# A change to a kernel

A Trainium2 kernel in raw Bass. Each change is traced through the code before it is run; then its result is given, and at the end why.

## The inputs

From the reference program:

~~~python
D_MODEL = 1024
BATCH = 1
SEQ = 256
DEPTH = 1
CHUNK = 64
SSM_INNER = 1024
SSM_HEAD_DIM = 64
SSM_HEADS = SSM_INNER // SSM_HEAD_DIM
SSM_GROUPS = 2
SSM_STATE = 128
SSM_CONV = 4
SSM_CONV_DIM = SSM_INNER + 2 * SSM_GROUPS * SSM_STATE
LRU_WIDTH = 1024
LRU_BLOCKS = 16
LRU_BLOCK = LRU_WIDTH // LRU_BLOCKS
LRU_CONV = 4
LRU_C = 8.0
FFN_DIM = 3072
FFN_CONV = 3
N_BRANCHES = 2
RMS_EPS = 1e-6
IN_SPLITS = (
    SSM_INNER,
    SSM_INNER + SSM_CONV_DIM,
    SSM_INNER + SSM_CONV_DIM + SSM_HEADS,
    SSM_INNER + SSM_CONV_DIM + SSM_HEADS + LRU_WIDTH,
    SSM_INNER + SSM_CONV_DIM + SSM_HEADS + 2 * LRU_WIDTH,
)
N_IN = SSM_INNER + SSM_CONV_DIM + SSM_HEADS + 2 * LRU_WIDTH + N_BRANCHES * D_MODEL
N_BRANCH = 4
BRANCH_W = D_MODEL // 2
DN_HEADS = 4
DN_DK = BRANCH_W // DN_HEADS
DN_DV = BRANCH_W // DN_HEADS
DN_CHUNK = 64
CONV_W = 4
GM_GROUPS = 4
GM_CH = BRANCH_W // GM_GROUPS
GM_CHUNK = 128
SW_HEADS = 8
SW_KV_HEADS = 2
SW_HD = BRANCH_W // SW_HEADS
def setup_inputs(seed=0):
    out = dict(first_inputs(seed))
    for name, value in second_inputs(seed + 1).items():
        if name != "x":
            out[name + "_2"] = value
    return out
def setup_inputs(seed=0):
    import zlib
    import numpy as np
    out = dict(_drawn_inputs(seed))
    spreads = {}
    factors = {'lru_br': 27.634,
     'lru_bi': 8.0,
     'gate_b': 7.344,
     'ffn_conv_b': 2.719,
     'norm_mem_2': 8.0,
     'gm_norm_2': 15.675,
     'sinks_2': 42.408,
     'a_log_2': 4.158,
     'dt_bias_2': 3.186,
     'dn_norm_2': 8.0,
     'spatial_b_2': 8.0}
    for name, (base, spread) in spreads.items():
        noise = np.random.default_rng([zlib.crc32(name.encode()), seed]).standard_normal(out[name].shape)
        drawn = base * np.exp(spread * noise) if base else spread * noise
        out[name] = __import__('jax').numpy.asarray(drawn.astype(out[name].dtype))
    for name, factor in factors.items():
        out[name] = (out[name] * factor).astype(out[name].dtype)
    return out
~~~

## The kernel

This version passes the check below. Parts that the changes do not touch are left out, as marked.

~~~python
from contextlib import ExitStack
import numpy as np
import concourse.bass as bass
from concourse import mybir
F = mybir.dt.float32
R = mybir.dt.float32r
BF = mybir.dt.bfloat16
I32 = mybir.dt.int32
ALU = mybir.AluOpType
ACT = mybir.ActivationFunctionType
AX = mybir.AxisListType
MUL, ADD, SUB, MAX, MIN = ALU.mult, ALU.add, ALU.subtract, ALU.max, ALU.min
P = 128
# ... lines 14 to 25 left out
def stream_list():
# ... lines 27 to 75 left out
    for n in ORDER:
        for half in range(2):
            for i in range(2):
                s.append((f"gt{n}_{half}_{i}", "moving", ("w_in_2", i, rng(GT + 1024 * n + 512 * half, 512))))
            s.append((f"up{n}_{half}", "up", (n, half)))
# ... lines 81 to 87 left out
PAR = [("mixpre", 8), ("cw", 48), ("cb", 12), ("snorm", 8), ("dskip", 8), ("lcw", 32),
       ("lcb", 8), ("br", 8), ("bi", 8), ("lam", 8), ("gb", 16), ("fpre", 8),
       ("fcw", 144), ("fcb", 48), ("pre2", 8), ("mem2", 8), ("cw2", 48), ("dnn", 1),
       ("sb", 4), ("sinks", 8), ("dtb", 1), ("alog", 1), ("dtb2", 1), ("alog2", 1)]
# ... lines 92 to 97 left out
CON = [("ident", 128), ("ones", 128), ("strict", 128),
       ("b16", 128), ("b32", 128), ("b64", 128)]
# ... lines 100 to 105 left out
def constants():
    r, c = np.arange(P)[:, None], np.arange(P)[None, :]
    neg = lambda ok: np.where(ok, 0.0, NEG)
    out = {
        "ident": np.eye(P),
# ... lines 111 to 113 left out
        "strict": np.where(c > r, 1.0, 0.0),
        "b16": np.where(c // 16 == r // 16, 1.0, 0.0),
# ... lines 116 to 123 left out
    def now(self, *event):
        self.n += 1
        self.at[event] = self.n
        return self.sem, 1
    def of(self, *event):
        return self.sem, self.at.get(event, 1) if Tally.counting else self.at[event]
# ... lines 130 to 178 left out
    def cols(self, name, together=False, mid=None):
        assert FIRST[name] == self.q, (name, self.q)
        n = LAST[name] - FIRST[name] + 1
        for j in range(n):
            self.unit(NS - 1 - j if together else NS - 1)
            if mid is not None and j < n - 1:
                mid()
            if not together:
                self.tick()
def pair(name):
    return {"g": name[:5], "u": name[:5], "w": name.split("_")[0], "m": "mv", "v": name[:2]}[name[0]]
def bank_table():
    bank, n = {}, 0
    for name, _, _ in STREAM:
# ... lines 193 to 206 left out
        elif name[:2] in ("gt", "up", "vu", "vv", "vz"):
# ... lines 208 to 222 left out
    before, had = {}, {}
    for name, b in bank.items():
        before[name] = had.get(b)
# ... lines 226 to 255 left out
def build_program(nc, ws, par, con, masks, bd, rows, swt, xin, xtok, min_, post, decay, gates2, out):
    ctx = ExitStack()
    with ctx:
# ... lines 259 to 277 left out
        def cn(name, n=P):
            return conT[:, COFF[name]:COFF[name] + n]
        ident, ones = cn("ident"), cn("ones")
# ... lines 281 to 303 left out
        INCL = sb("incl", [P, P], BF)
# ... lines 305 to 345 left out
        DL, DLT = (bdT[:, 8 * i:8 * i + 8, :].rearrange("p (a h) e -> p a h e", a=2) for i in range(2))
        WK = [ar(kb, 2, 4, 128) for kb in (4, 8, 78, 82, 86)]
# ... lines 348 to 373 left out
        def dn_levels():
            d, dT, d2, d2T = WK[0], WK[1], WK[2], WK[3]
# ... lines 376 to 388 left out
        d_const, a_const, g_const = tally("const_dve"), tally("const_act"), tally("const_pool")
# ... lines 390 to 400 left out
        p_dn, a_dn, d_dn = tally("dn_pe"), tally("dn_act"), tally("dn_dve")
# ... lines 402 to 486 left out
        def pe_program(e):
# ... lines 488 to 494 left out
            def tr(o, i):
                return e.transpose(o, i, ident[0:i.shape[0], 0:i.shape[0]])
# ... lines 497 to 589 left out
            def spread(bank, at, c, first):
                for hf in range(2):
                    m = mm(PB[bank][:, at + 128 * hf:at + 128 * hf + 128], NW[:, 0, c + hf:c + hf + 1].to_broadcast([P, P]),
                           ident, first and hf == 0)
# ... lines 594 to 634 left out
                        e.wait_ge(*d_dt.of("cols"))
                    for q in (2 * t, 2 * t + 1):
                        o, dq = PB[yb][64 * (q % 2):64 * (q % 2) + 64, :], DEC[q % 8]
                        mm(o[:, 0:T], XDT[:, 0, q, :], dq[:, 0:T], True, False)
                        m = mm(o[:, 128:T], XDT[:, 1, q, :], dq[:, T:384], False, True)
                    m.then_inc(*p_ssd.now("y", t))
                for t in range(8):
                    yield from walk.until(T_HEAD + 2 * t + 4)
                    y_pair(t)
                yield from walk.until(53)
                e.wait_ge(*d_ssd.of("gsum", 1))
                for g in range(2):
                    m = column_sums(3, 2 * g, [SSQ[:, 4 * g + k, :] for k in range(2)], g == 0, g == 1)
                m.then_inc(*p_ssd.now("gsum"))
                yield from walk.until(55)
                e.wait_ge(*d_rs.of("ssd"))
                e.wait_ge(*d_ssd.of("cb", 1))
                for g in range(2):
                    m = spread(4, T * g, 2 * g, g == 0)
                m.then_inc(*p_ssd.now("grow"))
                yield
            def lru_lane():
                for k in range(8):
                    yield from walk.until(T_LRU[k])
                    e.wait_ge(*d_cv.of(f"lx{k // 2}"))
                    if k == 0:
                        e.wait_ge(s_bd, 16)
                        e.wait_ge(*d_cv.of("xbc2"))
                    else:
                        e.wait_ge(*a_lru.of("i", k - 1))
                    mm(PB[7][:, 0:T], bdT[:, k, :], XC[:, k, :])
                    mm(PB[7][:, T:512], bdT[:, 8 + k, :], XC[:, k, :]).then_inc(*p_lru.now(k))
                yield
            def rows_lane():
                yield from walk.until(155)
                e.wait_ge(*a_rw.of("kd"))
                for q in range(4):
                    for hf in range(2):
                        m = tr(PB[6][:, 8 * (2 * q + hf):8 * (2 * q + hf) + 8], r8[q][:, 128 * hf:128 * hf + 128])
                m.then_inc(*p_rw.now("cols"))
                yield
            def dn_lane():
                q_, k_, v_ = QKV[:, 0:4, :], QKV[:, 4:8, :], QKV[:, 8:12, :]
                def bank(name):
                    n = DN_AT[name]
                    if n >= 3 and DN_SEQ[n - 3][0] not in ("vt0", "vt1"):
                        e.wait_ge(*dn_emptied(DN_SEQ[n - 3][0]))
                    return PB[dn_bank(name)]
                def prods(name, hf, l, r):
                    ps = bank(name)
                    for h in range(4):
                        m = mm(ps[:, 128 * h:128 * h + 128], l[:, hf, h, :], r[:, hf, h, :])
                    m.then_inc(*p_dn.now(name))
                def turn(name, tiles):
                    ps = bank(name)
                    for h, t in enumerate(tiles):
                        m = tr(ps[:, 128 * h:128 * h + 128], t)
                    m.then_inc(*p_dn.now(name))
                for hf in range(2):
                    yield from walk.until(161 + hf)
                    e.wait_ge(*a_silu.of("dnq3"))
                    turn(f"kt{hf}", [k_[:, h, 128 * hf:128 * hf + 128] for h in range(4)])
                yield from walk.until(163)
                e.wait_ge(*a_dn.of("sq"))
                for h in range(4):
                    m = column_sums(dn_bank("nq"), 2 * h, [QSQ[:, h, :]], h == 0, h == 3)
                m.then_inc(*p_dn.now("nq"))
                for hf in range(2):
                    yield from walk.until(165 + 2 * hf)
                    e.wait_ge(*a_silu.of("dnq5"))
                    turn(f"vt{hf}", [v_[:, h, 128 * hf:128 * hf + 128] for h in range(4)])
                for h in range(4):
                    yield from walk.until(170 + 2 * h)
                    if h == 0:
                        e.wait_ge(*d_dn.of("vt1"))
                    elif h == 3:
                        e.wait_ge(*d_dn.of("at", 0, 1))
                    for hf in range(2):
                        sl = slice(128 * hf, 128 * hf + 128)
                        m = mm(two(3 + h % 3)[:, hf, :].rearrange("p (w e) -> p w e", w=2), k_[:, h, sl], QKV[:, h:h + 5:4, sl])
# ... lines 715 to 721 stand in the diff
                    m.then_inc(*p_dn.now(f"tl{hf}"))
                Q = WK[4]
                for level, d, dT, d2, d2T in dn_levels():
                    for hf in range(2):
                        yield from walk.until(180 + 3 * level + (hf if level < 2 else 0))
                        if level == 2 and hf == 1:
                            yield
                        if level == 0:
                            e.wait_ge(*d_dn.of("db", hf))
                            e.wait_ge(*d_dn.of("dtb", hf))
                        else:
                            e.wait_ge(*a_dn.of(f"sq{level - 1}{hf}t"))
                        prods(f"sq{level}{hf}n", hf, dT, d)
                        if level < 2:
                            yield
                            prods(f"sq{level}{hf}t", hf, d, dT)
                    yield from walk.until((182, 185, 187)[level])
                    for hf in range(2):
                        if hf:
                            yield
                        e.wait_ge(*a_dn.of(f"sq{level}{hf}n"))
                        e.wait_ge(*(d_dn.of("q0", hf) if level == 0 else d_dn.of(f"inv{level - 1}{hf}")))
                        prods(f"inv{level}{hf}", hf, d2, Q)
                for n, name in enumerate((32, 64)):
                    C, Mq, Y = WK[0], WK[2], WK[1]
                    yield from walk.until(188 + 3 * n)
                    for hf in range(2):
                        e.wait_ge(*d_dn.of(f"inv{(2, 32)[n]}{hf}"))
                        turn(f"qt{name}{hf}", [Q[:, hf, h, :] for h in range(4)])
                    yield from walk.until(189 + 3 * n)
                    for hf in range(2):
                        if hf:
                            yield
                        e.wait_ge(*d_dn.of("c", name, hf))
                        prods(f"cq{name}{hf}", hf, C, Q)
                    yield from walk.until(190 + 3 * n)
                    for hf in range(2):
                        if hf:
                            yield
                        e.wait_ge(*a_dn.of(f"cq{name}{hf}"))
                        prods(f"inv{name}{hf}", hf, Mq, Y)
                U, W_ = WK[0], WK[1]
                for hf in range(2):
                    yield from walk.until(194 + hf)
                    e.wait_ge(*d_dn.of("inv641"))
                    prods(f"u{hf}", hf, Q, VB)
                    yield
                    prods(f"w{hf}", hf, KBE, Q)
                S = WK[2][:, 0, :, :]
                for c in range(4):
                    hf, r = c // 2, slice(64 * (c % 2), 64 * (c % 2) + 64)
                    if c > 0:
                        yield from walk.until(197 + 2 * c)
                        e.wait_ge(*d_dn.of("s", c))
                        ps = bank(f"vn{c}")
                        for h in range(4):
                            m = mm(ps[r, 128 * h:128 * h + 128], W_[:, hf, h, r], S[:, h, :])
                        m.then_inc(*p_dn.now(f"vn{c}"))
                    yield from walk.until(198 + 2 * c)
                    e.wait_ge(*(d_dn.of(f"vn{c}") if c else a_dn.of("w1")))
                    if c < 3:
                        ps = bank(f"kv{c}")
                        for h in range(4):
                            m = mm(ps[:, 128 * h:128 * h + 128], KT[r, hf, h, :], U[r, hf, h, :])
                        m.then_inc(*p_dn.now(f"kv{c}"))
                        yield
                    ps = bank(f"o{c}")
                    for h in range(4):
                        o = ps[r, 128 * h:128 * h + 128]
                        if c > 0:
                            mm(o, QKV[:, h, 64 * c:64 * c + 64], S[:, h, :], h == 0, False)
                        m = mm(o, ET[r, hf, h, r], U[r, hf, h, :], c == 0 and h == 0, True)
                    m.then_inc(*p_dn.now(f"o{c}"))
                yield from walk.until(209)
                for i in range(2):
                    if i:
                        yield
                    e.wait_ge(*d_dn.of("on", 1))
                    turn(f"ot{i}", [ONT[:, n % 2, 2 * i + n // 2, :] for n in range(4)])
                yield
            def gm_xm_lane():
# ... lines 803 to 839 left out
                for gp in range(2):
# ... lines 841 to 844 left out
                    else:
                        e.wait_ge(*d_br.of(1, "low", 0))
# ... lines 847 to 1013 left out
            for at, n in enumerate(ORDER):
                yh, yl = BRB[at % 2]
                for hf in range(2):
# ... lines 1017 to 1025 left out
                    for j in range(2):
                        u = walk.unit()
                        split_ready(u)
                        if j == 0 and hf == 0 and n == 1:
                            e.wait_ge(*d_br.of(1, "low", 1))
# ... lines 1031 to 1033 left out
                        turned(f"up{n}_{hf}", u, 2 * j, yh, yl, j == 0, j == 1).then_inc(*unit.now(u))
# ... lines 1035 to 1039 left out
        def act_program(e):
# ... lines 1041 to 1197 left out
            def dn_lane():
# ... lines 1199 to 1227 left out
                for n, name in enumerate((32, 64)):
                    Mq, Y = WK[2], WK[1]
# ... lines 1230 to 1235 left out
                U, W_ = WK[0], WK[1]
# ... lines 1237 to 1301 left out
            def gates(i):
                walk.cols(f"g{i}", i == 0)
                chunk_done(f"g{i}")
                if i == 0:
                    e.wait_ge(*d_const.of("hb"))
# ... lines 1307 to 1310 left out
            def xbc_first(i):
# ... lines 1312 to 1318 left out
                if i == 0:
                    e.wait_ge(*g_const.of("masks"))
# ... lines 1321 to 1433 left out
            def split_branch(at, n):
# ... lines 1435 to 1437 left out
                else:
                    chunk_done(f"up{ORDER[at - 2]}_1")
# ... lines 1440 to 1453 left out
            for at, n in enumerate(ORDER):
                for hf in range(2):
# ... lines 1456 to 1477 left out
                    walk.cols(f"up{n}_{hf}")
# ... lines 1479 to 1488 left out
        def dve_program(e):
            def split(q):
                e.wait_ge(*hi.of(q))
                e.tensor_tensor(WL[q % NS][:, :], RAW[q % NR][:, :], WH[q % NS][:, :].bitcast(F), SUB).then_inc(*lo.now(q))
            walk = Walk(split)
            def tt(o, a, b, op):
                return e.tensor_tensor(o, a, b, op)
# ... lines 1496 to 1552 left out
            def h_parts(tag, f, x, w, bank):
                e.wait_ge(*p_norm.of(tag, "row"))
                for k in range(9):
                    if k < 8:
                        stt(f[:, k, :], x[:, k, :], pc(w, k), PB[bank][:, 0:T], MUL, MUL).then_inc(*d_f.now(tag, k))
                    if k % 2:
                        q = k - 1
                        e.wait_ge(*a_hh.of(tag, q))
                        tt(Hl[:, q, :], f[:, q, :], Hh[:, q, :].bitcast(F), SUB).then_inc(*d_hl.now(tag, q))
# ... lines 1562 to 1590 left out
            def token_norm(post, pre, q):
# ... lines 1592 to 1612 left out
                for k in range(8):
                    e.wait_ge(*a_hh.of(pre, k | 1))
                    stt(Hl[:, k, :], half(TURN_BANK[pre][k // 2], k % 2), pc(pre, k), Hh[:, k, :].bitcast(F), MUL, SUB).then_inc(*d_hl.now(pre, k))
# ... lines 1616 to 1654 left out
            def ssd_lane():
# ... lines 1656 to 1659 left out
                ts(dtr, dtr, pc("dtb")[0:16, :], ADD).then_inc(*d_dt.now("biased"))
# ... lines 1661 to 1669 left out
                tt(INCL[:, :], cn("strict"), ident, ADD).then_inc(*d_const.now("incl"))
                for g in range(2):
                    yield from walk.until(14 + g)
                    e.wait_ge(*p_ssd.of("cb", g))
                    if g == 0:
                        e.wait_ge(*d_const.of("incl"))
# ... lines 1676 to 1730 left out
            def lru_lane():
# ... lines 1732 to 1757 left out
                for q in range(4):
                    yield from walk.until(47 + q)
                    sl = slice(2 * q, 2 * q + 2)
                    e.wait_ge(*a_yb.of(q))
                    tt(YBl[:, sl, :], XC[:, sl, :], YBh[:, sl, :].bitcast(F), SUB).then_inc(*d_yb.now(q))
                yield
            def rows_lane():
                yield from walk.until(148)
                e.wait_ge(*a_rw.of("a"))
                ts(an2[0:8, :], an2[0:8, :], -1.0, MUL).then_inc(*d_rw.now("a"))
                e.wait_ge(*a_rw.of("beta"))
                ts(r8[1], half(BANK["dn_ba"], 0)[0:8, :], pc("dtb2")[0:8, :], ADD).then_inc(*d_ev.now("dn_ba"))
                ts(r8[0], r8[0], 0.5, MUL, 0.5, ADD).then_inc(*d_rw.now("beta"))
                e.wait_ge(*d_ev.of("dn_ba"))
                yield from softplus(d_rw, 148, r8[1], r8[1], [r8[2], r8[3], r8[4]], a_rw.of("exp"))
                ts(r8[2], r8[1], an2[0:8, :], MUL).then_inc(*d_rw.now("g"))
                e.wait_ge(*d_rw.last())
                e.wait_ge(*g_rw.of("keep"))
                e.tensor_tensor_scan(r8[1], r8[5], r8[2], 0.0, MUL, ADD).then_inc(*d_rw.now("gc"))
                yield from walk.until(153)
                g4 = ROW[0:8, 1, :].rearrange("p (c t) -> p c t", c=4)
                e.wait_ge(*d_rw.of("gc"))
                tt(ROW[0:8, 3, :].rearrange("p (c t) -> p c t", c=4), g4[:, :, 63:64].to_broadcast([8, 4, 64]), g4,
                   SUB).then_inc(*d_rw.now("kd"))
                yield from walk.until(155)
                e.wait_ge(*p_rw.of("cols"))
                e.tensor_copy(dc, PB[6][:, 0:64].rearrange("p (q a b) -> p q a b", q=4, a=2)).then_inc(*d_rw.now("dc"))
                e.wait_ge(*d_rw.of("dc"))
                ts(ngc, dc[:, 1, :, :], -1.0, MUL).then_inc(*d_rw.now("ngc"))
                tt(bge, dc[:, 0, :, 0:4], dc[:, 2, :, 4:8], MUL).then_inc(*d_rw.now("bge"))
                yield
            def dn_lane():
                v_of = dn_bank
                MASKS = {n: cn(n).unsqueeze(1).to_broadcast([P, 4, P]) for n in ("strict", "b16", "b32", "b64")}
                idb = ident.unsqueeze(1).to_broadcast([P, 4, P])
                Q = WK[4]
                def update(name, hf, op):
                    e.wait_ge(*p_dn.of(name))
                    tt(Q[:, hf, :, :], Q[:, hf, :, :], heads(v_of(name)), op).then_inc(*d_dn.now(name))
                def by_token(o, src, s):
                    return tt(o, src, s.unsqueeze(2).to_broadcast([P, 4, 128]), MUL)
                yield from walk.until(162)
                ts(HDNN, pc("dnn"), 0.5, MUL).then_inc(*d_dn.now("hdnn"))
                e.wait_ge(*d_rw.of("bge"))
                for hf in range(2):
                    e.wait_ge(*a_dn.of("ksq", hf))
                    by_token(KBE[:, hf, :, :], heads(v_of(f"kt{hf}")), bge[:, hf, :]).then_inc(*d_dn.now("kbe", hf))
                yield from walk.until(163)
                e.wait_ge(*p_dn.of("nq"))
                ts(QEPS.rearrange("p (f h) -> p f h", f=2), PB[v_of("nq")][:, 0:8].rearrange("p (h f) -> p f h", f=2),
                   128 * EPS, MUL, 128 * EPS * EPS, ADD).then_inc(*d_dn.now("nq"))
                ts(NW[:, 1, 0:8], KSUM, EPS, ADD).then_inc(*d_rs.now("dnk", "v"))
                newton("dnk", NW, 8)
                kr, kv = (NW[:, i, 0:8].rearrange("p (a b) -> p a b", a=2) for i in range(2))
                e.wait_ge(*d_rs.of("dnk"))
                stt(VBS, kv, -2.0, kr, MUL, MUL).then_inc(*d_dn.now("norm"))
                tt(KINV, kr, kr, MUL).then_inc(*d_dn.now("kinv"))
                e.wait_ge(*d_dn.of("norm"))
                tt(VBS, VBS, dc[:, 0, :, 0:4], MUL).then_inc(*d_dn.now("vbs"))
                e.wait_ge(*d_dn.of("kinv"))
                tt(KTS, KINV, dc[:, 3, :, 4:8], MUL).then_inc(*d_dn.now("kts"))
                e.wait_ge(*d_dn.of("kts"))
                for hf in range(2):
                    by_token(KT[:, hf, :, :], heads(v_of(f"kt{hf}")), KTS[:, hf, :]).then_inc(*d_dn.now(f"kt{hf}"))
                for hf in range(2):
                    yield from walk.until(165 + 2 * hf)
                    e.wait_ge(*p_dn.of(f"vt{hf}"))
                    e.wait_ge(*d_dn.of("vbs"))
                    by_token(VB[:, hf, :, :], heads(v_of(f"vt{hf}")), VBS[:, hf, :]).then_inc(*d_dn.now(f"vt{hf}"))
                for h in range(4):
                    yield from walk.until(171 + 2 * h)
                    e.wait_ge(*p_dn.of("kk", h))
                    e.wait_ge(*a_dn.of("dec", h))
                    for hf in range(2):
                        kk = PB[3 + h % 3][:, 256 * hf:256 * hf + 256]
                        ki = KINV[:, hf, h:h + 1]
                        stt(DLT[:, hf, h, :], kk[:, 128:256], ki, ET[:, hf, h, :], MUL, MUL).then_inc(*d_dn.now("l", h, hf))
                        e.wait_ge(*d_dn.of("l", h, hf))
                        stt(ET[:, hf, h, :], kk[:, 0:128], ki, ET[:, hf, h, :], MUL, MUL).then_inc(*d_dn.now("at", h, hf))
                        tt(DLT[:, hf, h, :], DLT[:, hf, h, :], BG[:, h, 128 * hf:128 * hf + 128], MUL).then_inc(*d_dn.now("lb", h, hf))
                    e.tensor_copy(DLAST[:, h, :], BG[:, 8 + h, 63:T:64])
# ... lines 1839 to 1854 stand in the diff
                for level in range(3):
                    yield from walk.until((182, 185, 187)[level])
                    for hf in range(2):
                        update(f"inv{level}{hf}", hf, ADD)
                for n, name in enumerate((32, 64)):
                    yield from walk.until(188 + 3 * n)
                    for hf in range(2):
                        e.wait_ge(*d_dn.of(f"inv{(2, 32)[n]}1"))
                        tt(WK[0][:, hf, :, :], DL[:, hf, :, :], MASKS[f"b{name}"], MUL).then_inc(*d_dn.now("c", name, hf))
                    yield from walk.until(190 + 3 * n)
                    for hf in range(2):
                        update(f"inv{name}{hf}", hf, SUB)
                U, S = WK[0], WK[2][:, 0, :, :]
                for c in range(4):
                    hf, r = c // 2, slice(64 * (c % 2), 64 * (c % 2) + 64)
                    if c > 0:
                        yield from walk.until(197 + 2 * c)
                        e.wait_ge(*p_dn.of(f"vn{c}"))
                        tt(U[r, hf, :, :], U[r, hf, :, :], PB[v_of(f"vn{c}")][r, :].rearrange("p (h e) -> p h e", h=4),
                           SUB).then_inc(*d_dn.now(f"vn{c}"))
                    yield from walk.until(198 + 2 * c)
                    if c == 0:
                        e.wait_ge(*p_dn.of("kv0"))
                        e.tensor_copy(S, heads(v_of("kv0"))).then_inc(*d_dn.now("kv0"))
                        d_dn.also("s", 1)
                    elif c < 3:
                        e.wait_ge(*p_dn.of(f"o{c}"))
                        for h in range(4):
                            m = stt(S[:, h, :], S[:, h, :], DLAST[:, h, c:c + 1], PB[v_of(f"kv{c}")][:, 128 * h:128 * h + 128], MUL, ADD)
                        m.then_inc(*d_dn.now(f"kv{c}"))
                        d_dn.also("s", c + 1)
                yield
            def dn_out_lane():
                yield from walk.until(206)
                e.wait_ge(*a_dn.of("osq", 1))
                e.wait_ge(*d_dn.of("nq"))
                stt(NW[:, 1, 0:8], OSUM, 1.0 / 128, QEPS, MUL, ADD).then_inc(*d_rs.now("dno", "v"))
                newton("dno", NW, 8)
                yield from walk.until(208)
                e.wait_ge(*d_rs.of("dno"))
                for hf in range(2):
                    tt(ONT[:, hf, :, :], OTK[:, hf, :, :], NW[:, 0, 4 * hf:4 * hf + 4].unsqueeze(2).to_broadcast([P, 4, 128]),
                       MUL).then_inc(*d_dn.now("on", hf))
                for i in range(2):
                    yield from walk.until(210 + i)
                    sl = slice(2 * i, 2 * i + 2)
                    e.wait_ge(*p_dn.of(f"ot{i}"))
                    e.wait_ge(*d_ev.of("dnz1"))
                    stt(QKV[:, sl, :], two(dn_bank(f"ot{i}")), HDNN, DZ[:, sl, :], MUL, MUL).then_inc(*d_dn.now("y", i))
                yield
            def row_max(ps, spans, which, scale, sink):
                mx, nm, sm_, es = soft_stats(which)
                for i, (a_, b_) in enumerate(spans):
                    m = e.tensor_reduce(mx[:, i:i + 1], ps[:, a_:b_], AX.X, MAX)
                return m, mx, nm
            def gm_xm_lane():
                yield from walk.until(168)
                e.wait_ge(s_sp, 32)
                e.wait_ge(*d_const.of("incl"))
                tt(swtT, swtT, INCL[:, :].unsqueeze(1).to_broadcast([P, 4, P]), MUL).then_inc(*d_gm.now("ws"))
                yield from walk.until(169)
                e.wait_ge(*a_gm.of("sq", 1))
                ts(NW2[:, 1, 0:2], VSUM, 1.0 / 512, MUL, EPS, ADD).then_inc(*d_rs.now("gm", "v"))
                newton("gm", NW2, 2)
                e.wait_ge(*d_rs.of("gm"))
                for n in range(2):
                    stt(VN[:, n, :], GV[:, n, :], NW2[:, 0, n:n + 1], GROW, MUL, MUL).then_inc(*d_gm.now("v", n))
                for gp in range(2):
                    yield from walk.until(171 + gp)
                    e.wait_ge(*p_gm.of("s", gp))
                    e.wait_ge(*a_ev.of("free", "vu", 1))
                    for g in (2 * gp, 2 * gp + 1):
                        u = GU[:, :, 128 * g:128 * g + 128]
                        m = stt(u, two(7)[:, g % 2, :].rearrange("p (n f) -> p n f", n=2), pc("sb", g), u, ADD, MUL)
                    m.then_inc(*d_gm.now("y", gp))
                mx, nm, sm_, es = soft_stats(0)
                ex = PX[:, 0:512]
                for h in range(4):
                    yield from walk.until(T_XM[h][0])
                    e.wait_ge(*p_xm.of("s", h))
# ... lines 1935 to 1948 left out
                for gp in range(2):
# ... lines 1950 to 1952 left out
                    tt(yl, two(7), yh.bitcast(F), SUB).then_inc(*d_br.now(1, "low", gp))
# ... lines 1954 to 1984 left out
            for k in range(8):
                e.wait_ge(*a_xw.of(k))
                stt(YBl[:, k, :], X[:, k, :], pc("mixpre", k), YBh[:, k, :].bitcast(F), MUL, SUB).then_inc(*d_xw.now(k))
# ... lines 1988 to 1992 left out
            e.tensor_copy(ROWR, PB[7][:, 0:T]).then_inc(*d_const.now("row"))
            chunk_done("dt")
            e.wait_ge(*d_const.of("row"))
# ... lines 1996 to 2000 left out
            ts(hgb, pc("gb", 0, 16), 0.5, MUL).then_inc(*d_const.now("hb"))
# ... lines 2002 to 2032 left out
            for i in range(4):
                walk.cols(f"pl{i}")
                if i == 2:
                    for k in range(0, 8, 2):
                        e.wait_ge(*a_ya.of(k))
                        tt(Hl[:, k, :], XBC[:, k, :], Hh[:, k, :].bitcast(F), SUB).then_inc(*d_ya.now(k))
# ... lines 2039 to 2041 left out
            def merge(i):
# ... lines 2043 to 2049 left out
                stt(YBl[:, 2 * i:2 * i + 2, :], o, 0.5, YBh[:, 2 * i:2 * i + 2, :].bitcast(F), MUL, SUB).then_inc(*d_mg.now(i))
# ... lines 2051 to 2069 left out
                b, c = BANK[name], 2 * (j % 2)
                taps(name, [(half(b, 0), FC[:, c, :], j), (half(b, 1), FC[:, c + 1, :], 24 + j)], "fcw", 48, 3)
                if j % 2 == 1 and 3 <= j < 23:
                    walk.cols(f"fd{(j - 3) // 2}")
            walk.four(3)
            token_norm("fpost", "pre2", FIRST["mk2"])
            walk.cols("mk2", True)
            walk.cols("mk3")
            walk.cols("dn_ba", True)
            for i in range(6):
                name = f"dnq{i}"
                walk.cols(name)
                taps(name, [(half(BANK[name], j), QKV[:, 2 * i + j, :], 2 * i + j) for j in range(2)], "cw2", 12, 4)
            ts(NSINK, pc("sinks", 0, 8), -1.0, MUL)
            def gated(name, dst):
                e.wait_ge(*a_ev.of("tanh", name))
                stt(dst, dst, 1.0, two(BANK[name]), ADD, MUL).then_inc(*d_ev.now(name))
            for name in MIDDLE[6:]:
                walk.cols(name)
                i = int(name[-1]) if name[-1].isdigit() else 0
                sl = slice(2 * i, 2 * i + 2)
                if name[:3] in ("xmz", "swz", "dnz"):
                    gated(name, {"xmz": XZ, "swz": SZ, "dnz": DZ}[name[:3]][:, sl, :])
                elif name == "vz1":
                    for tk in range(2):
                        e.wait_ge(*a_ev.of("tanh", "vz", tk))
                        stt(GV[:, tk, :], GV[:, tk, :], 1.0, PB[BANK["vz", tk]][:, :], ADD, MUL).then_inc(*d_ev.now("free", "vz", tk))
                    e.wait_ge(*d_gm.of("y", 1))
                    for tk in range(2):
                        e.wait_ge(*d_ev.of("free", "vz", tk))
                        stt(GU[:, tk, :], GU[:, tk, :], 0.5, GV[:, tk, :], MUL, MUL).then_inc(*d_gm.now("z", tk))
            def split_merged(hf, q):
                sl = slice(4 * hf + 2 * q, 4 * hf + 2 * q + 2)
                e.wait_ge(*a_m2.of(hf, q))
                stt(Hl[:, sl, :], two(3 + q), 0.5, Hh[:, sl, :].bitcast(F), MUL, SUB).then_inc(*d_acc.now("lo", hf, q))
            for at, n in enumerate(ORDER):
                for hf in range(2):
                    for i in range(2):
                        if hf == 0 and i == SPLIT_AT[n] and n != 1:
                            yh, yl = BRB[at % 2]
                            for k in (0, 2):
                                e.wait_ge(*a_br.of(n, k))
                                tt(yl[:, k, :], YF[n][:, k, :], yh[:, k, :].bitcast(F), SUB).then_inc(*d_br.now(n, k))
                        walk.cols(f"gt{n}_{hf}_{i}")
                    name = f"up{n}_{hf}"
                    if at == 3 and hf == 1:
                        split_merged(0, 0)
                        split_merged(0, 1)
                    walk.unit()
                    walk.tick()
                    walk.unit()
                    for tk in range(2):
                        src, o, ga = PB[BANK[name, tk]][:, :], M2[hf][:, tk, :], GTH[hf][:, tk, :]
                        e.wait_ge(*tokens_done(name, tk))
                        e.wait_ge(*a_ev.of("free", f"gt{n}_{hf}", tk))
                        if at == 0:
                            e.wait_ge(*d_xm.of("y", 3))
                            stt(o, ga, 1.0, src, ADD, MUL).then_inc(*d_acc.now("free", name, tk))
                            d_acc.also("acc", 0, hf, tk)
                        else:
                            stt(ga, ga, 1.0, src, ADD, MUL).then_inc(*d_acc.now("free", name, tk))
                            e.wait_ge(*d_acc.last())
                            tt(o, o, ga, ADD).then_inc(*d_acc.now("acc", at, hf, tk))
                    walk.tick()
            walk.cols("w2o0_0", True)
            walk.cols("w2o1_0", True)
            split_merged(1, 0)
            split_merged(1, 1)
            walk.four(0)
            for tk in range(2):
                row_bias("post2", 0, tk)
                weighted("post2", tk, 0)
                weighted("post2", tk, 1)
                row_rsqrt("post2", 0, tk)
                post_added("post2", tk)
        def pool_program(e):
            walk = Walk(lambda q: None)
            def tt(o, a, b, op):
                return e.tensor_tensor(o, a, b, op)
            def h_low(tag, f):
# ... lines 2150 to 2155 stand in the diff
                    sl = slice(2 * q, 2 * q + 2)
                    e.wait_ge(*a_mh.of(use, q))
                    tt(Hl[:, sl, :], MEMF[:, sl, :], Hh[:, sl, :].bitcast(F), SUB).then_inc(*g_mh.now(use, q))
            def ffn_lane():
                for j in range(24):
                    yield from walk.until(T_FU[j] + 2)
                    e.wait_ge(*a_fh.of(j))
                    tt(YBl[:, j % 8, :], FF[:, j % 2, :], YBh[:, j % 8, :].bitcast(F), SUB).then_inc(*g_fl.now(j))
                yield
            def lru_lane():
                tr, ti = SC0, SC1
                for q in range(4):
                    yield from walk.until(36 + 2 * q)
                    sl = slice(2 * q, 2 * q + 2)
                    e.wait_ge(*a_lru.of("root"))
                    tt(ti[:, sl, :], ti[:, sl, :], XC[:, sl, :], MUL).then_inc(*g_lru.now("bx", q))
                yield
            def rows_lane():
                yield from walk.until(148)
                e.wait_ge(*unit.of(LAST["dn_ba"]))
                e.memset(r8[5], 1.0).then_inc(*g_rw.now("ones"))
                e.wait_ge(*g_rw.of("ones"))
                e.memset(r8[5][:, 0:T:64], 0.0).then_inc(*g_rw.now("keep"))
                yield
            def dn_lane():
                for h in range(4):
                    yield from walk.until(166 + 2 * h)
                    if h == 0:
                        e.wait_ge(s_gates[1], 16)
                        e.wait_ge(*p_dn.of("nq"))
                        e.wait_ge(*d_rw.of("ngc"))
                        e.wait_ge(*g_const.of("maskD"))
                    for hf in range(2):
                        e.tensor_scalar(ET[:, hf, h, :], BG[:, 4 + h, 128 * hf:128 * hf + 128], ngc[:, hf, 4 + h:5 + h], None,
                                        ADD).then_inc(*g_dn.now("diff", h, hf))
                    for hf in range(2):
                        e.wait_ge(*g_dn.of("diff", h, hf))
                        m = tt(ET[:, hf, h, :], ET[:, hf, h, :], maskD[:, :], ADD)
                    m.then_inc(*g_dn.now("seg", h))
                yield
            walk.lanes = [ffn_lane(), lru_lane(), rows_lane(), dn_lane()]
            walk.cols("dt", True)
            walk.cols("xbc4")
            walk.cols("xbc5")
            h_low("mix", SC1)
            for i in range(4):
                walk.cols(f"g{i}", i == 0)
                if i == 1:
                    e.wait_ge(s_msk, 16)
                    e.wait_ge(s_con, 16)
                    e.tensor_copy(maskW[:, :], MSK[:, 0:384])
                    e.tensor_copy(maskD[:, :], MSK[:, 384:512]).then_inc(*g_const.now("maskD"))
                    e.tensor_copy(identB[:, :], ident).then_inc(*g_const.now("masks"))
                walk.cols(f"xbc{i}")
            for i in range(4):
                walk.cols(f"lx{i}")
                walk.cols(f"z{i}")
            for i in range(4):
                walk.cols(f"ly{i}")
            for i in range(4, 8):
# ... lines 2216 to 2222 stand in the diff
                        e.wait_ge(*a_ya.of(k))
                        tt(Hl[:, k, :], XBC[:, k, :], Hh[:, k, :].bitcast(F), SUB).then_inc(*g_ya.now(k))
            for i in range(4):
                walk.cols(f"ps{i}")
            walk.cols("wo0_0", True)
            walk.cols("wo1_0", True)
            walk.four(4)
            mem_low(1, LAST["wo1_1"])
            walk.cols("mk0")
            walk.cols("mk1")
            for j in range(24):
                walk.cols(f"fu{j}", j == 0)
                if j % 2 == 1 and 3 <= j < 23:
                    walk.cols(f"fd{(j - 3) // 2}")
            walk.four(3)
            mem_low(2, LAST["fd11"])
            walk.cols("mk2", True)
            walk.cols("mk3")
            walk.cols("dn_ba", True)
            for name in MIDDLE:
                walk.cols(name)
            for at, n in enumerate(ORDER):
                for hf in range(2):
                    for i in range(2):
                        if hf == 0 and i == SPLIT_AT[n] and n != 1:
                            yh, yl = BRB[at % 2]
                            for k in (1, 3):
                                e.wait_ge(*a_br.of(n, k))
                                tt(yl[:, k, :], YF[n][:, k, :], yh[:, k, :].bitcast(F), SUB).then_inc(*g_br.now(n, k))
                        walk.cols(f"gt{n}_{hf}_{i}")
                    walk.cols(f"up{n}_{hf}")
            walk.cols("w2o0_0", True)
            walk.cols("w2o1_0", True)
            walk.four(0)
        programs = (sp_program, act_program, dve_program, pool_program, pe_program)
        Tally.counting = True
        for program in programs:
            program(Count())
        for t in tallies:
            t.n = 0
        Tally.counting = False
        block = ctx.enter_context(nc.Block())
        @block.sync
        def _(e):
            sp_program(e)
        @block.scalar
        def _(e):
            act_program(e)
        @block.vector
        def _(e):
            dve_program(e)
        @block.gpsimd
        def _(e):
            pool_program(e)
        @block.tensor
        def _(e):
            pe_program(e)
def lay_out(i):
    i = {k: np.asarray(v) for k, v in i.items()}
    tiles = lambda v: np.ascontiguousarray(v.reshape(-1, P).T)
    ws = np.zeros((len(STREAM), P, 2048), np.float32)
    for n, (name, kind, c) in enumerate(STREAM):
        if kind == "down":
            v = i["w_ffn_down"][0][256 * c:256 * c + 256].reshape(2, P, 1024)
        elif kind == "up":
            v = i["w_up_2"][0][c[0]][:, 512 * c[1]:512 * c[1] + 512]
            if c[0] == 2:
                v = v[np.concatenate([heads_apart(0, k) for k in range(4)])]
            v = v.reshape(4, P, 512)
        elif kind == "moving":
            v = i[c[0]][0][512 * c[1]:512 * c[1] + 512][:, c[2]].reshape(4, P, 512)
        else:
            v = i[kind][0][:, c].reshape(8, P, len(c) // P, P).transpose(2, 0, 1, 3)
        if v.ndim == 4:
            v = v.reshape(-1, P, v.shape[-1])
        ws[n, :, 0:WIDTH[n]] = v.transpose(1, 0, 2).reshape(P, WIDTH[n])
    rows = lambda v: tiles(v[0]) if v[0].ndim == 1 else np.concatenate([tiles(r) for r in v[0]], 1)
    low = lambda v, at: np.concatenate([np.zeros((at, 1), np.float32), v[0][:, None], np.zeros((P - at - v.shape[1], 1), np.float32)], 0)
    cols = {
        "mixpre": rows(i["mix_pre_norm"]), "cw": rows(i["ssm_conv_w"]),
# ... lines 2303 to 2308 left out
        "sb": i["spatial_b_2"][0].reshape(4, P).T, "sinks": np.repeat(i["sinks_2"], P, 0), "dtb": low(i["ssm_dt_bias"], 0),
        "alog": low(i["ssm_a_log"], 0), "dtb2": low(i["dt_bias_2"], 4), "alog2": low(i["a_log_2"], 4),
# ... lines 2311 to 2340 left out
~~~

## The check

Each version is built for the chip and then run in the instruction-level simulator with its race detector on. The run must end, and the outputs must be finite and agree with the reference within bounds. A version can fail by a data race, a semaphore race, a deadlock, NaN or inf, wrong values, a read of memory that it has not written, or a refusal by the build. The simulator fills memory that was never written with NaN and refuses most reads of bytes that still belong to an earlier tile.

## Change 1, to the kernel above

~~~diff
--- before.py
+++ after.py
@@ -715,7 +715,7 @@
                     m.then_inc(*p_dn.now("kk", h))
                 yield from walk.until(179)
                 for hf in range(2):
-                    e.wait_ge(*d_dn.of("strict", hf))
+                    e.wait_ge(*d_dn.of("lb", 3, 1))
                     ps = PB[dn_bank(f"tl{hf}")]
                     for h in range(4):
                         m = tr(ps[:, 128 * h:128 * h + 128], DLT[:, hf, h, :])
@@ -1839,16 +1839,14 @@
                     e.wait_ge(*p_dn.of("kk", h))
                     tt(QKV[:, h, :], QKV[:, h, :], BG[:, 8 + h, :], MUL).then_inc(*d_dn.now("qg", h))
                 yield from walk.until(178)
+                e.wait_ge(*g_const.of("strict"))
                 e.wait_ge(*d_dn.of("lb", 3, 1))
                 for hf in range(2):
-                    tt(DLT[:, hf, :, :], DLT[:, hf, :, :], MASKS["strict"], MUL).then_inc(*d_dn.now("strict", hf))
+                    tt(WK[1][:, hf, :, :], DLT[:, hf, :, :], MASKS["strict"], MUL).then_inc(*d_dn.now("dtb", hf))
                 yield from walk.until(179)
                 for hf in range(2):
                     e.wait_ge(*a_dn.of(f"tl{hf}"))
                     tt(WK[0][:, hf, :, :], DL[:, hf, :, :], MASKS["b16"], MUL).then_inc(*d_dn.now("db", hf))
-                for hf in range(2):
-                    e.wait_ge(*d_dn.of("strict", hf))
-                    tt(WK[1][:, hf, :, :], DLT[:, hf, :, :], MASKS["b16"], MUL).then_inc(*d_dn.now("dtb", hf))
                 for hf in range(2):
                     e.wait_ge(*d_dn.of("dtb", hf))
                     tt(Q[:, hf, :, :], idb, WK[1][:, hf, :, :], SUB).then_inc(*d_dn.now("q0", hf))
@@ -2150,6 +2148,13 @@
                 for k in range(1, 8, 2):
                     e.wait_ge(*a_hh.of(tag, k))
                     tt(Hl[:, k, :], f[:, k, :], Hh[:, k, :].bitcast(F), SUB).then_inc(*g_hl.now(tag, k))
+            def block_masks():
+                up, low = cn("strict"), cn("b16")
+                e.wait_ge(*d_const.of("incl"))
+                tt(up, low, up, MUL).then_inc(*g_const.now("strict"))
+                tt(low, low, ident, SUB).then_inc(*g_const.now("off"))
+                e.wait_ge(*g_const.of("off"))
+                tt(low, low, up, SUB).then_inc(*g_const.now("strict"))
             def mem_low(use, behind):
                 e.wait_ge(*lo.of(behind))
                 for q in range(4):
@@ -2216,7 +2221,9 @@
                 walk.cols(f"g{i}")
             walk.tick()
             walk.tick()
-            for i in range(4):
+            walk.cols("pl0")
+            block_masks()
+            for i in range(1, 4):
                 walk.cols(f"pl{i}")
                 if i == 2:
                     for k in range(1, 8, 2):
~~~

### Trace

1. The hunks, in order.
 - PE, unit 179: the wait before the `tl{hf}` transposes moves from `d_dn.of("strict", hf)` to `d_dn.of("lb", 3, 1)`. It reads DLT and writes the `dn_bank("tl*")` banks.
 - DVE, units 178 and 179: a wait on `g_const.of("strict")` is added. The in-place strict mask of DLT goes. `WK[1] = DLT * strict` now carries event `dtb` at 178, and the old b16 `dtb` pair goes.
 - Pool: `block_masks()` is added. It rewrites `cn("strict")` and `cn("b16")` in `conT`, with three increments of `g_const`.
 - Pool main: `pl0` is peeled off, `block_masks()` is called, and the loop runs 1..3.

2. Mask values. Before: strict = [c > r], b16 = [same 16-block].
 - First tt: up = b16·strict, 1 where c > r inside a 16-block.
 - Second: low = b16 − ident, 1 in the block except on the diagonal.
 - Third: low = low − up. Examples: (r=3,c=5) gives 1−0−1 = 0; (5,3) gives 1−0−0 = 1; (5,5) gives 1−1−0 = 0; (3,20) gives 0−0−0 = 0.
 So `b16` becomes the strictly lower part inside a 16-block, with exact 0/1 values.

3. WK[1]. Old: DLT·strict·b16. New: DLT·(strict·b16). Equal.

4. WK[0]. Old: (DLT·strict)ᵀ·b16, strictly lower in 16-blocks. New: DLTᵀ times the strictly lower block mask. A position (r,c) with r>c takes DLT[c,r], which strict used to keep at 1. Equal there, and zero elsewhere, as before. DLT has to be finite for the masked entries, and it was multiplied by zeros before as well.

5. Does the unmasked diagonal of DL reach anything else? DL is also read by `tt(WK[0][:, hf, :, :], DL[:, hf, :, :], MASKS[f"b{name}"], MUL)` for 32 and 64. DLT is kk·ki·ET·BG. ET also serves unmasked as the attention factor in `mm(o, ET[r, hf, h, r], U...)`, so `maskD` must already zero c<r and keep the diagonal. The upper half of DL is therefore zero, but its diagonal is about beta. The definitions of `b32` and `b64` are in left-out lines. The algorithm constrains them: step 32 computes Q − Q·Cᵀ·Q, where Q already inverts the 16-blocks. If C contained entries inside the 16-blocks, the subtraction would count them twice and the passing kernel would be wrong. So b32 likely excludes the 16-blocks and b64 the 32-blocks, and with them both exclude the diagonal. If so, the extra diagonal is multiplied by zero.

6. The name `strict` is used twice on `g_const`. `now` sets `self.at[event] = self.n`, so the later call wins. Printed order on Pool: maskD=1, masks=2, then strict=3, off=4, strict=5 (if no unseen increment lies between). The DVE is traced before Pool in the real pass, but `at` survives from the counting pass; only `t.n` is zeroed. DVE therefore reads 5, the final value, covering both masks. Existing waits for maskD and masks keep their smaller values, as the new increments come later.

7. Hazards inside `block_masks`. The first tt reads low and up, and writes up. The second reads low and ident, and writes low, with no wait. It needs nothing the first wrote, but overwrites what the first reads. All operands lie on the same partitions, and the Trainium skill says core k serves its own 16 partitions and starts N+1 only when it has finished its share of N. So on the chip each core's reads of low precede its writes; that alone does not show that the race detector accepts the missing wait. The third tt reads both results across instructions; `e.wait_ge(*g_const.of("off"))`, value 4, needs both earlier increments.

8. Initial contents and earlier readers of these constants. `e.wait_ge(s_con, 16)` stands on Pool at g1, before pl0, so the load has landed. The DVE reads strict in `tt(INCL[:, :], cn("strict"), ident, ADD)` and increments `d_const` "incl"; Pool waits for it before writing. The gm lane reads INCL rather than strict. The other printed readers of strict and b16 are the DVE products at 178 and 179, behind the wait for 5. Readers in left-out lines cannot be excluded, for instance in the SSD lane, but that lane's g==0 step waits for `incl`, pointing to INCL as its mask.

9. Operand legality. Pool tensor_tensor runs on SBUF [128,128] tiles of `conT`, which the DVE uses without a bitcast and adds as plain data. There is no PSUM operand. Adds and multiplies in place are ordinary.

10. Could the new waits close a cycle? Pool waits for incl, produced by the DVE lane before `walk.until(14 + g)`. Pool reaches pl0 later in its stream, having passed the xbc and g columns. DVE waits for 5 at unit 178, after the mk, fu and dn stages, while Pool posts it after pl0. No DVE work needed by Pool before pl0 sits behind unit 178.

11. PE at 179. For both hf it waits for `lb`,3,1. The last h=3 trip posts l, at, lb for hf 0, then for hf 1; lb(3,1) is the last DLT write, and the DVE is strict FIFO, so reaching that count implies the writes of h=0..2 too. Nothing rewrites DLT afterwards: the in-place mask is gone. PE and DVE then both only read it. No printed line still asks for `d_dn.of("strict", …)`; the ACT lane's lines are left out, but its `tl` copy naturally waits on `p_dn`.

12. WK[1] is written one unit earlier, before the wait on `a_dn.of("tl*")`. Could an older user of kb 8–12 be active? The remaining guards are lb(3,1), p_dn kk 3 and a_dn dec 3, so PE has finished nq, vt and kk, and ACT its decays. The arena map is left out. An xm or gm buffer there would already have been at hazard unless only the tl wait ordered it, which the printed lines do not show. This stays the residual risk.

13. Consumers. q0 waits `dtb`,hf and reads WK[1]. PE level 0 waits both `db` and `dtb` before `prods("sq0…")`. With dtb now ahead of db, both names still have their own counts. WK[0] still waits `a_dn.of(f"tl{hf}")`. In the masks' DVE use, b16 at 179 follows the same `strict` wait in stream order.

14. Pool walk. Original order: pl0, pl1, pl2 (with the Hl work), pl3. The new order is the same: `FIRST[name] == self.q` holds and `i == 2` is still met once.

15. Weighing. Values agree algebraically, given that b32/b64 exclude inner blocks, which the inversion demands. The riskiest new access is Pool's overwrite of strict and b16 in place; it is closed by `e.wait_ge(*d_const.of("incl"))` on one side and the DVE's `e.wait_ge(*g_const.of("strict"))` at 5 on the other. The earlier WK[1] write is next. The forecast is that the version passes.

Verdict before the run: it passes the check (chance of passing: 84 in 100).

### Result

The version passed the check. It also gave the right result on a Trainium2 chip.

## Why change 1 passed

A near version failed with a data race:

~~~text
PsumBankConflict: PSUM bank conflict (core 0): PE WRITE(bank3) and the earlier DVE READ(bank3) both use PSUM bank 3, partitions 0-31, and nothing orders them: the earlier instruction is DVE instruction #850 and engine PE is only synchronized with DVE instructions through #848.
[cut]
~~~

From that version to this one:

~~~diff
--- before.py
+++ after.py
@@ -716,5 +716,5 @@
                 yield from walk.until(179)
                 for hf in range(2):
-                    e.wait_ge(*d_dn.of("lb", 3, hf))
+                    e.wait_ge(*d_dn.of("lb", 3, 1))
                     ps = PB[dn_bank(f"tl{hf}")]
                     for h in range(4):
~~~

The easiest place to break is the PE's first write for `tl0`. It takes `ps = PB[dn_bank(f"tl{hf}")]` directly, not through the helper `bank(name)`, which holds the `dn_emptied` wait, and the explicit semaphore wait must also prove the PSUM bank drained.

For h=3 the DVE reads `kk = PB[3 + h % 3]`, bank 3. Its order is l, at, lb for hf 0, then l, at, lb for hf 1. The near version's first trip waited only for `("lb", 3, 0)`, leaving l(3,1) and at(3,1) still to read bank 3. The message says PE WRITE(bank3) was synchronized through #848 while DVE #850 reads. Counting one id per compute instruction, likely lb(3,0) is #848 and at(3,1) is #850; the message does not name them.

Waiting for `("lb", 3, 1)` covers both reads as well as all DLT writes. In the earlier kernel `d_dn.of("strict", hf)` gave the same cover, because the DVE posted `strict` after its own wait for `("lb", 3, 1)`.

The deciding rule, nothing orders two engines on one bank × quadrant without a semaphore, is in the message and in the skill's PSUM page. The masks hold by `d_const` "incl" before Pool writes and `g_const` "strict" before the DVE reads.

The trace in hindsight. The forecast was right. Steps 2 to 8 decided it: the mask algebra, the repeated `strict` name resolving to the last Pool increment, and the waits around the in-place rewrite. Step 11 established the true h=3 order and that `("lb", 3, 1)` comes last, but used it only for DLT; it never asked whether the transposes' PSUM bank was still being read, which is the risk the near version shows. Step 5 inferred the content of `b32` and `b64`, step 8 left hidden readers of the masks open, and step 12 left the arena map open; all three rest on left-out lines. The pass and the right result on the chip settle them for these inputs.

To carry over. When a PE wait is moved to an earlier event of another engine, check it against that engine's last read of the PSUM bank about to be written as well as against the operand's last write, especially where the bank is taken without the usual emptied-bank helper.
